# A change to a kernel

A Trainium2 kernel in Tile. Each change is traced through the code before it is run; then its result is given, and at the end why.

## The inputs

From the reference program:

~~~python
D_MODEL = 1024
BATCH = 1
SEQ = 1024
DEPTH = 1
N_META = 16
HEAD_DIM = 64
N_Q_HEADS = 8
N_KV_HEADS = 2
GQA_GROUP = N_Q_HEADS // N_KV_HEADS
ATTN_WIDTH = N_Q_HEADS * HEAD_DIM
KV_WIDTH = N_KV_HEADS * HEAD_DIM
WINDOW = 128
BLOCK = 128
CONV_WIDTH = D_MODEL // 2
CONV_TAPS = 31
N_BRANCHES = 2
REL_BUCKETS = 32
REL_MAX_DIST = 128
D_FF = 2816
FFN_TAPS = 3
LN_EPS = 1e-5
DEEPNORM_ALPHA = (2.0 * DEPTH) ** 0.25
DEEPNORM_BETA = (8.0 * DEPTH) ** -0.25
IN_COLS = ATTN_WIDTH + 2 * KV_WIDTH + 2 * CONV_WIDTH + N_BRANCHES * D_MODEL
kernel_name = "hybrid_conformer_swa_sink_gated"
_drawn_inputs = setup_inputs
def setup_inputs(seed: int = 0) -> dict:
    key = jax.random.key(seed)
    ks = jax.random.split(key, 24)
    def nrm(k, shape, s):
        return jax.random.normal(k, shape, jnp.float32) * s
    col_scale = jnp.ones((IN_COLS,), jnp.float32).at[
        ATTN_WIDTH + KV_WIDTH:ATTN_WIDTH + 2 * KV_WIDTH].set(DEEPNORM_BETA)
    return {
        "x": nrm(ks[0], (BATCH, SEQ, D_MODEL), 1.0),
        "meta_tokens": nrm(ks[1], (N_META, D_MODEL), 1.0),
        "in_ln_g": 1.0 + nrm(ks[2], (D_MODEL,), 0.02),
        "in_ln_b": nrm(ks[3], (D_MODEL,), 0.02),
        "rel_bias": nrm(ks[4], (REL_BUCKETS, N_Q_HEADS), 0.1),
        "w_in": nrm(ks[5], (DEPTH, D_MODEL, IN_COLS), D_MODEL ** -0.5) * col_scale,
        "b_in": nrm(ks[6], (DEPTH, IN_COLS), 0.01),
        "attn_sinks": nrm(ks[7], (DEPTH, N_Q_HEADS), 0.5),
        "w_attn_proj": nrm(ks[8], (DEPTH, ATTN_WIDTH, D_MODEL), ATTN_WIDTH ** -0.5 * DEEPNORM_BETA),
        "conv_dw": nrm(ks[9], (DEPTH, CONV_TAPS, CONV_WIDTH), CONV_TAPS ** -0.5),
        "conv_dw_b": nrm(ks[10], (DEPTH, CONV_WIDTH), 0.01),
        "conv_ln_g": 1.0 + nrm(ks[11], (DEPTH, CONV_WIDTH), 0.02),
        "conv_ln_b": nrm(ks[12], (DEPTH, CONV_WIDTH), 0.02),
        "w_conv_proj": nrm(ks[13], (DEPTH, CONV_WIDTH, D_MODEL), CONV_WIDTH ** -0.5 * DEEPNORM_BETA),
        "w_out": nrm(ks[14], (DEPTH, D_MODEL, D_MODEL), D_MODEL ** -0.5 * DEEPNORM_BETA),
        "ln1_g": 1.0 + nrm(ks[15], (DEPTH, D_MODEL), 0.02),
        "ln1_b": nrm(ks[16], (DEPTH, D_MODEL), 0.02),
        "ffn_w_up": nrm(ks[17], (DEPTH, D_MODEL, 2 * D_FF), D_MODEL ** -0.5 * DEEPNORM_BETA),
        "ffn_dw": nrm(ks[18], (DEPTH, FFN_TAPS, 2 * D_FF), FFN_TAPS ** -0.5),
        "ffn_dw_b": nrm(ks[19], (DEPTH, 2 * D_FF), 0.01),
        "ffn_w_down": nrm(ks[20], (DEPTH, D_FF, D_MODEL), D_FF ** -0.5 * DEEPNORM_BETA),
        "ln2_g": 1.0 + nrm(ks[21], (DEPTH, D_MODEL), 0.02),
        "ln2_b": nrm(ks[22], (DEPTH, D_MODEL), 0.02),
    }
def setup_inputs(seed=0):
    import zlib
    import numpy as np
    out = dict(_drawn_inputs(seed))
    spreads = {}
    factors = {'meta_tokens': 4.318,
     'in_ln_g': 2.769,
     'in_ln_b': 2.976,
     'rel_bias': 8.0,
     'b_in': 8.0,
     'attn_sinks': 64.0,
     'w_attn_proj': 3.868,
     'conv_dw_b': 25.983,
     'conv_ln_g': 62.82,
     'conv_ln_b': 64.0,
     'ln1_g': 7.747,
     'ln1_b': 7.767,
     'ffn_dw_b': 27.079,
     'ln2_g': 20.568,
     'ln2_b': 21.279}
    for name, (base, spread) in spreads.items():
        noise = np.random.default_rng([zlib.crc32(name.encode()), seed]).standard_normal(out[name].shape)
        drawn = base * np.exp(spread * noise) if base else spread * noise
        out[name] = __import__('jax').numpy.asarray(drawn.astype(out[name].dtype))
    for name, factor in factors.items():
        out[name] = (out[name] * factor).astype(out[name].dtype)
    return out
~~~

## The kernel

This version passes the check below. Parts that the changes do not touch are left out, as marked.

~~~python
from contextlib import ExitStack, contextmanager
import numpy as np
import concourse.bass as bass
import concourse.tile as tile
from concourse import mybir
from concourse._compat import with_exitstack
import concourse._compat as _compat
def _quiet(msg, *args, **kwargs):
    pass
_compat.warn_once_per_call_stack = _quiet
_compat.log.warn_once_per_call_stack = _quiet
try:
# ... lines 13 to 15 left out
F = mybir.dt.float32
R = mybir.dt.float32r
# ... lines 18 to 20 left out
P = 128
D = 1024
KC = D // P
NMETA = 16
S = 1024
# ... lines 26 to 28 left out
HD = 64
NH = 8
NKV = 2
# ... lines 32 to 37 left out
NB = S // P
# ... lines 39 to 58 left out
J_BAND, J_META, J_META0, J_METAQ, J_LEN = 0, 384, 400, 544, 564
def bias_table():
# ... lines 61 to 64 left out
    e = np.zeros((33, J_LEN), np.float32)
    for j in range(J_LEN):
# ... lines 67 to 79 left out
_W = (58 + 2 * KC, NH, 176, P, TAPS * CH)
COLS = [(sum(_W[:i]), sum(_W[:i + 1])) for i in range(len(_W))]
N_COLS = sum(_W)
@with_exitstack
def tile_hybrid_layer(
    ctx: ExitStack, tc: tile.TileContext,
    x, meta_tokens, cols_in, table_in, ln0_in, w_z, w_ab, w_out, ln1_in, w_up, w_down, ln2_in, out,
):
    nc = tc.nc
    PSUM = bass.MemoryType.PSUM
    def dram(ap, offset, dims):
        return bass.AP(tensor=ap.tensor, offset=ap.offset + offset, ap=[list(d) for d in dims])
    def load(o, i):
        return nc.sync.dma_start(out=o, in_=i)
    def store(o, i):
        return nc.scalar.dma_start(out=o, in_=i)
    def f32(ap):
        return ap.bitcast(F)
    def after(ins, first):
        tc.add_manual_dep(ins.ins, first.ins.name, mybir.DependencyInfo(
            mybir.DependencyClass.NoSync, mybir.DependencyReason.SCHED_ONLY), reason="order of work")
    @contextmanager
    def rank(p):
        saved = tc.cur_priority
        tc.cur_priority = p
        yield
        tc.cur_priority = saved
    const = ctx.enter_context(tc.tile_pool(name="const", bufs=1, side="left"))
    wraw_p = ctx.enter_context(tc.tile_pool(name="wraw", bufs=2, side="left"))
    wsp_p = ctx.enter_context(tc.tile_pool(name="wsp", bufs=2, side="left"))
    small = ctx.enter_context(tc.tile_pool(name="small", bufs=4, side="left"))
    const2 = ctx.enter_context(tc.tile_pool(name="const2", bufs=1, side="left"))
    constr = ctx.enter_context(tc.tile_pool(name="constr", bufs=1, side="right"))
    arena = ctx.enter_context(tc.tile_pool(name="arena", bufs=1, side="left"))
    dpool = ctx.enter_context(tc.tile_pool(name="scratch", bufs=1, space=bass.MemoryType.DRAM))
    FA = arena.tile([P, 6144], F, name="FA")
    RHC = arena.tile([P, KC * T], R, name="RHC")
    RHO = arena.tile([P, KC * T], R, name="RHO")
    OB = arena.tile([P, 4 * U], F, name="OB")
    v1d = dpool.tile([NH, J_LEN], F, name="v1d")
    vd = dpool.tile([P, NH, J_LEN], F, name="vd")
    kd = dpool.tile([P, T], F, name="kd")
    qd = dpool.tile([P, 2 * 4 * U], F, name="qd")
    rd = dpool.tile([NH, S], F, name="rd")
    sgd = dpool.tile([2, KC, P, U], F, name="sgd")
    h0d = dpool.tile([U, D], F, name="h0d")
    h1d = dpool.tile([S, D], F, name="h1d")
    fd = dpool.tile([FC, P, S], F, name="fd")
    td, sd = (dpool.tile([FH, P, 4 * 512], F, name=n) for n in ("td", "sd"))
    ps_stack = ExitStack()
    pat = ps_stack.enter_context(tc.tile_pool(name="pat", bufs=1, space=PSUM, reuse_waits="tile"))
    qsp_stack = ExitStack()
    qsp = qsp_stack.enter_context(tc.tile_pool(name="qsp", bufs=2, side="right", reuse_waits="tile"))
    start = ExitStack()
    sp = start.enter_context(tc.tile_pool(name="start", bufs=1, side="right", reuse_waits="tile"))
    eps = const2.tile([P, 1], F, name="eps")
    nsink = const2.tile([P, 2 * NH], F, name="nsink")[:, :NH]
    with rank(0):
        nc.vector.memset(eps, EPS)
        nc.scalar.activation(nsink[:, 0:1], eps, AF.Abs_reciprocal_sqrt)
    xm = sp.tile([P, D], F, name="xm")
    with rank(0):
        nc.gpsimd.memset(xm[32:64], 0.0)
        nc.gpsimd.memset(xm[64:96], 0.0)
    with rank(-1):
        for i in range(2):
            store(xm[i * NMETA:(i + 1) * NMETA], meta_tokens)
    xt = []
    def load_x(j):
        t = sp.tile([P, D], F, name=f"x{j}", tag="x", bufs=8)
        load(t, x[0, j * P:(j + 1) * P, :])
        xt.append(t)
    for j in range(NB):
        with rank((10, 11, 15, 17, 18, 20, 21, 22)[j]):
            load_x(j)
    tc.cur_priority = RK_START
    n_right, n_kept = COLS[2][0], COLS[-1][0]
    colr = constr.tile([P, n_right], F, name="colr")
    coll = const.tile([P, n_kept - n_right + 24], F, name="coll")[:, :n_kept - n_right]
    with rank(12):
        load(coll, cols_in[:, n_right:n_kept])
        load(colr, cols_in[:, :n_right])
    colA, sink = (colr[:, a:b] for a, b in COLS[:2])
# ... lines 163 to 171 stand in the diff
    b0col = lambda k: colA[:, 38 + k:39 + k]
    cdwb = lambda c: colA[:, 46 + c:47 + c]
    clng = lambda c: colA[:, 50 + c:51 + c]
    clnb = lambda c: colA[:, 54 + c:55 + c]
    g1col = lambda k: colA[:, 58 + k:59 + k]
    b1col = lambda k: colA[:, 66 + k:67 + k]
    ffw = lambda t, c: cff[:, t * 44 + c:t * 44 + c + 1]
    def ones_of(pool, behind=None, dtype=R):
        t = pool.tile([P, P], dtype, name="ones", tag="ones", bufs=1)
        if dtype is F:
            ins = nc.vector.memset(t, 1.0 / CW)
        else:
            ins = nc.vector.tensor_scalar(t, ident, 0.0, 1.0 / CW, OP.mult, OP.add)
        if behind is not None:
            after(ins, behind)
        return t
    ones = ones_of(sp, dtype=F)
    qb = const2.tile([P, 4], F, name="qb")
    half_ = constr.tile([P, 1], F, name="half")
    nc.vector.memset(half_, 0.5)
    def ln_stats(srcs, pool=None, tag="", bufs=4, behind=None, half_stats=None):
        pool = pool or small
        J = len(srcs)
        n = max(n for _, n in srcs)
        mv = pool.tile([P, J, 2], F, name="mv", tag="mv" + tag, bufs=bufs)
        if any(m < n for _, m in srcs):
            nc.vector.memset(mv, 1.0)
        for j, (src, m) in enumerate(srcs):
            st = half_stats or small.tile([P, 2, 6], F, name="st")
            for i in range(0 if half_stats is None else 2, 2):
                ins = nc.vector.bn_stats(st[:m, i, :], src[:, i * 512:(i + 1) * 512])
                if behind is not None:
                    after(ins, behind)
                    behind = None
            nc.vector.bn_aggr(mv[:m, j], st[:m].rearrange("p a b -> p (a b)"))
        sd = pool.tile([P, 2, J], F, name="sd", tag="sd" + tag, bufs=bufs)
        t_, r_ = (sd[:n, i] for i in range(2))
        var = mv[:n, :, 1]
        nc.scalar.activation(r_, var, AF.Abs_reciprocal_sqrt, bias=eps[:n], scale=1.0)
        nc.vector.scalar_tensor_tensor(t_, var, EPS, r_, OP.add, OP.mult)
        nc.vector.scalar_tensor_tensor(t_, t_, -0.5, r_, OP.mult, OP.mult)
        nc.vector.scalar_tensor_tensor(r_, t_, 1.5, r_, OP.add, OP.mult)
        return [(mv[:m, j, 0:1], r_[:m, j:j + 1]) for j, (_, m) in enumerate(srcs)]
    def h0(k, hl, a, b):
        o = k * ZA if a < ZA else KC * ZA + k * ZN - ZA
        return (RHO, RHC)[hl][:, o + a:o + b]
    gb = sp.tile([P, 2, D], F, name="gb")
    load(gb[:, :, :].rearrange("p a b -> p (a b)"), dram(ln0_in, 0, [[0, P], [1, 2 * D]]))
    gb_scaled = []
    def residual(src, mu, rs, n, first, dst):
        if not gb_scaled:
            gb_scaled.append(1)
            after(nc.vector.tensor_scalar(gb, gb, ALPHA, None, OP.mult), last_split[3])
        src = src[:n]
        nc.vector.scalar_tensor_tensor(src, src, mu[:n], gb[:n, 0], OP.subtract, OP.mult)
        nc.vector.scalar_tensor_tensor(src, src, rs[:n], gb[:n, 1], OP.mult, OP.add)
        load(dst, src[first:n])
    tc.cur_priority = RK_QKV
    def wraw(shape):
        return wraw_p.tile(shape, F, name="wr", tag="wr")
    def split(raw, hi, lo, behind=None):
        ins = nc.scalar.copy(hi, raw)
        if behind is not None:
            after(ins, behind)
        return nc.vector.tensor_tensor(lo, raw, f32(hi), OP.subtract)
    def chunks(t):
        return [t[:, o:o + D].rearrange("p (k c) -> p k c", k=KC) for o in W_AT]
    def wsp(dtype=R):
        return wsp_p.tile([P, W_LEN], dtype, name="w", tag="w")
    def wsp_flat(dtype=R):
        t = wsp(dtype)
        return [t[:, o:o + D] for o in W_FLAT]
    fills, cin_done, gate_mm, gate_last = [0], [], {}, []
    last_fill, last_split, z_last = [], [], []
    def weights(shape, fill):
        fills[0] += 1
        n = fills[0]
        own = n == 3
        raw = OB[:, 0:D].rearrange("p (k c) -> p k c", k=KC) if own else wraw(shape)
        with rank({1: 13, 2: 16, 3: 19, 4: 23}.get(n, RK_SPLIT)):
            last_fill.append(fill(raw))
        hi, lo = chunks(sp.tile([P, W_LEN], R, name="w3") if own else wsp())
        if n <= 3:
            return hi, lo, raw
        with rank(RK_SPLIT):
            last_split.append(split(raw, hi, lo))
            if n == 7:
                after(last_split[-1], cin_done[-1])
        return hi, lo
    def product(ps, terms, behind=None):
        n = len(terms)
        for i, (ah, al, bh, bl) in enumerate(terms):
            ins = nc.tensor.matmul(ps, al, bh, start=i == 0, stop=False)
            if i == 0 and behind is not None:
                after(ins, behind)
# ... lines 267 to 269 left out
    def z_group(wt, g, a, b, evac):
        hi, lo = wt
        ps = pat.tile([P, 512], F, name="ps_z", tag="mm", bufs=3)
        last = product(ps[:, :b - a], [(hi[:, k], lo[:, k], h0(k, 0, a, b), h0(k, 1, a, b)) for k in range(KC)],
                       z_last[-1] if z_last else None)
        z_last.append(last)
        with rank(RK_EVAC):
# ... lines 277 to 281 left out
    def in_cols(m):
        return lambda raw: load(raw, w_z[m])
# ... lines 284 to 290 left out
    def k_evac(g, a, b, ps):
        t = stage(b - a)
        nc.scalar.activation(t, ps, AF.Identity, bias=bcol(4), scale=1.0)
        store(kd[:, a:b], t)
# ... lines 295 to 299 left out
    def q_evac(r):
        def evac(g, a, b, ps):
# ... lines 302 to 306 left out
            for hl, (put, x) in enumerate(((store, f32(h)), (load, f32(l)))):
# ... lines 308 to 318 left out
    def in_order():
        done = []
        def put(ins):
            if done:
                after(ins, done[-1])
            done.append(ins)
            return ins
        return put, done
    (dv, dv_done), (ac, ac_done), (pe, pe_done) = (in_order() for _ in range(3))
    V = nc.vector
# ... lines 329 to 332 left out
    def stat(t, *js):
        J = len(tokens[t])
        if t not in norms:
            norms[t] = [sp.tile([P, J, 2], F, name=f"mv{t}")] + [sp.tile([P, J], F, name=f"{n}{t}") for n in "trm"]
        for j in js:
            x_, n = src_of(j)
            st_ = small.tile([P, 2, 6], F, name="st")
            for i in range(2):
                dv(V.bn_stats(st_[:n, i], x_[:, i * 512:(i + 1) * 512]))
            dv(V.bn_aggr(norms[t][0][:n, tokens[t].index(j)], st_[:n].rearrange("p a b -> p (a b)")))
    def scales():
        dv(V.tensor_scalar(qb, colA[:, 0:4], HD ** -0.5, None, OP.mult))
        dv(V.tensor_scalar(colA[:, 10:30], colA[:, 10:30], 0.5, None, OP.mult))
        dv(V.tensor_scalar(nsink, sink, -1.0, None, OP.mult))
    half_st = {}
    c15 = sp.tile([P, 1], F, name="c15")
    nc.vector.memset(c15, 1.5)
    def half_stat(t, j, i):
        if t not in norms:
            norms[t] = [sp.tile([P, len(tokens[t]), 2], F, name=f"mv{t}")] + [
                sp.tile([P, len(tokens[t])], F, name=f"{n}{t}") for n in "trm"]
        if i == 0:
            half_st[j] = small.tile([P, 2, 6], F, name="st")
        dv(V.bn_stats(half_st[j][:, i], xt[j][:, i * 512:(i + 1) * 512]))
        if i == 1:
            dv(V.bn_aggr(norms[t][0][:, tokens[t].index(j)], half_st[j][:, :].rearrange("p a b -> p (a b)")))
# ... lines 359 to 362 left out
    def newton(t):
        n = src_of(tokens[t][0])[1]
        mv, t_, r_, m_ = (x_[:n] for x_ in norms[t])
        stt = V.scalar_tensor_tensor
        dv(stt(t_, mv[:, :, 1], EPS, r_, OP.add, OP.mult))
        dv(stt(t_, t_, -0.5, r_, OP.mult, OP.mult))
        dv(stt(r_, t_, 1.5, r_, OP.add, OP.mult))
        dv(stt(m_, mv[:, :, 0], -1.0, r_, OP.mult, OP.mult))
# ... lines 371 to 382 left out
    def norm(t, j, on_dve, halves=(0, 512)):
        x_, n = src_of(j)
        i = tokens[t].index(j)
        mv, t_, r_, m_ = norms[t]
        if halves[0] == 0:
            xns[j] = sp.tile([P, D], F, name="xn", tag="xn", bufs=4) if j >= 0 else xm
        to = xns[j] if j >= 0 else xm[96:]
        for a in halves:
            if on_dve:
                dv(V.tensor_scalar(to[:, a:a + 512], x_[:, a:a + 512], r_[:n, i:i + 1], m_[:n, i:i + 1], OP.mult, OP.add))
            else:
                ac(nc.scalar.activation(to[:, a:a + 512], x_[:, a:a + 512], AF.Identity, bias=m_[:n, i:i + 1],
                                        scale=r_[:n, i:i + 1]))
        if halves[-1]:
            later.append((x_, mv[:n, i, 0:1], r_[:n, i:i + 1], n, j))
    GT = [(-1, 0, 1), (2, 3, 4), (5, 6, 7)]
    turned, tms = {}, {}
    def turns(g, *ks):
        n = len(GT[g])
        c = HG[g][1] - HG[g][0]
        at = {}
        for k in ks:
            at[k] = pat.tile([P, 512], F, name="ps_h0", tag="st"[k % 2], bufs=2)
            turned[g, k] = at[k][:, n * P - c:n * P]
        for tiles in (GT[g][:2], GT[g][2:]):
            for k in ks:
                for j in tiles:
                    i = GT[g].index(j)
                    pe(nc.tensor.transpose(at[k][:, i * P:(i + 1) * P], xns[j][:, k * P:(k + 1) * P], ident))
    def scaled(g, *ks):
        a, b = HG[g]
        for k in ks:
            tm = FA[:, 1044 + 272 * k:][:, :272] if g == 0 else sp.tile([P, 384], F, name="tm", tag="tm", bufs=5)
            ac(nc.scalar.activation(tm, turned[g, k], AF.Identity, bias=b0col(k), scale=g0col(k)))
            tms[g, k] = tm
    def high(g, *ks, on_dve=False):
        a, b = HG[g]
        for k in ks:
            if on_dve:
                dv(V.tensor_copy(h0(k, 0, a, b), tms[g, k]))
            else:
                ac(nc.scalar.copy(h0(k, 0, a, b), tms[g, k]))
    def low(g, *ks):
        a, b = HG[g]
        for k in ks:
            dv(V.tensor_tensor(h0(k, 1, a, b), tms[g, k], f32(h0(k, 0, a, b)), OP.subtract))
    def parts(g, *ks):
        for k in ks:
            high(g, k, on_dve=True)
            low(g, k)
    first = [weights([P, KC, P], in_cols(m)) for m in (4, 5, 0)]
    evacs0 = [k_evac, v_evac, q_evac(0)]
    def whigh(i):
        ac(nc.scalar.copy(first[i][0], first[i][2]))
    def wlow(i):
        hi, lo, raw = first[i]
        last_split.append(dv(V.tensor_tensor(lo, raw, f32(hi), OP.subtract)))
    sums0 = {}
    def span(i, g):
        a, b = HG[g]
        return (U0 if i == 2 and g == 0 else a), b
    def z_first(g, tiles, *ks, raw=False):
        for i in tiles:
            a, b = span(i, g)
            if ks[0] == 0:
                sums0[i] = pat.tile([P, 512], F, name="ps_z", tag="mm", bufs=3)[:, :b - a]
        for k in ks:
            for i in tiles:
                a, b = span(i, g)
                hi, lo, w = first[i]
                if raw:
                    pe(nc.tensor.matmul(sums0[i], w[:, k], tms[g, k][:, a - HG[g][0]:], start=k == 0, stop=k == KC - 1))
                    continue
                for j, (w, hl) in enumerate(((lo, 0), (hi, 0), (hi, 1))):
                    ins = nc.tensor.matmul(sums0[i], w[:, k], h0(k, hl, a, b), start=k + j == 0,
                                           stop=k == KC - 1 and j == 2)
                    if j == 0:
                        pe(ins)
                    pe_done.append(ins)
    def evac(g, *tiles):
        for i in tiles:
            a, b = span(i, g)
            with rank(RK_EVAC):
# ... lines 466 to 473 stand in the diff
    norm(0, -1, False, (0,))
    stat(1, 0)
    stat(1, 1)
    table(1)
    norm(0, -1, False, (512,))
    newton(1)
# ... lines 480 to 485 stand in the diff
    z_first(0, (0,), 0, raw=True)
    for k in range(4):
        scaled(0, k + 1)
        turns(0, k + 4)
        z_first(0, (0,), k + 1, raw=True)
    parts(0, 0)
    scaled(0, 5, 6, 7)
    z_first(0, (0,), 5, 6, 7, raw=True)
    evac(0, 0)
    stat(2, 3)
    stat(2, 4)
    table(2)
    whigh(1)
    z_first(0, (1,), *range(8), raw=True)
    evac(0, 1)
    newton(2)
    norm(2, 2, True)
    norm(2, 4, True)
    whigh(2)
    norm(2, 3, False)
    wlow(2)
    high(0, *range(1, 8))
    low(0, *range(1, 8))
    turns(1, 0, 1, 2, 3)
    scaled(1, 0, 1, 2, 3)
    z_first(0, (2,), *range(8))
    evac(0, 2)
    wlow(1)
    turns(1, 4, 5, 6, 7)
    stat(3, 5)
    high(1, 0, 1, 2, 3)
    low(1, 0, 1)
    scaled(1, 4)
    half_stat(3, 6, 0)
    low(1, 2)
    scaled(1, 5)
    high(1, 4)
    half_stat(3, 6, 1)
    low(1, 3)
    scaled(1, 6)
    high(1, 5)
    half_stat(3, 7, 0)
    low(1, 4)
    scaled(1, 7)
    high(1, 6, 7)
    half_stat(3, 7, 1)
    low(1, 5)
    table(3)
    low(1, 6, 7)
    whigh(0)
    wlow(0)
    newton(3)
    norm(3, 5, True)
    norm(3, 6, False)
    norm(3, 7, True)
    for k in range(8):
        z_first(1, (1, 2), k)
    evac(1, 1, 2)
    z_first(1, (0,), 0, 1, 2)
    turns(2, 0, 1, 2, 3)
    scaled(2, 0, 1, 2, 3)
    parts(2, 0, 1, 2, 3)
    z_first(1, (0,), 3, 4, 5)
    turns(2, 4, 5, 6, 7)
    scaled(2, 4, 5, 6, 7)
    parts(2, 4, 5, 6, 7)
    z_first(1, (0,), 6, 7)
    evac(1, 0)
    for i in range(3):
        z_first(2, (i,), *range(8))
# ... lines 556 to 566 stand in the diff
    tc.cur_priority = RK_RESID
    for src, mu, rs, n, j in later:
        if j >= 0:
            residual(src, mu, rs, n, 0, h0d[2 + j * P:2 + (j + 1) * P, :])
        else:
            residual(src, mu, rs, NMETA, U0, h0d[0:2, :])
    start.close()
    att = ExitStack()
    cp = att.enter_context(tc.tile_pool(name="cin", bufs=2, side="right", reuse_waits="tile"))
    cdw = cp.tile([P, TAPS * CH], F, name="cdw", tag="cdw", bufs=1)
    cdw_in = load(cdw, cols_in[:, n_kept:])
    ap = att.enter_context(tc.tile_pool(name="att", bufs=1, side="right", reuse_waits="tile"))
    Kx = [ap.tile([P, NB, 144], R, name=f"kx{g}") for g in range(NKV)]
    V = ap.tile([P, NB, NKV, 2, HD], R, name="v")
    vm = ap.tile([P, NKV, 2, HD], R, name="vm")
    pmTs = [ap.tile([P, 512], R, name=f"pmT{i}") for i in range(2)]
    bias = ap.tile([P, NH, 272], F, name="bias")
    bias0 = ap.tile([P, NH, 16], F, name="bias0")
    biasq = ap.tile([2, NH, 16], F, name="biasq")
    L8 = NH * J_LEN
    tc.cur_priority = RK_QKV + 1000
    acc = [FA[:, a:a + U] for a in (0, T, T + U, T + 2 * U)]
    def conv_chunk(c):
        sig = {}
        def g_evac(g, a, b, ps):
            sig[g] = stage(b - a)
            nc.scalar.activation(sig[g], ps, AF.Tanh, bias=bcol(10 + c), scale=0.5)
            nc.scalar.activation(sig[g], sig[g], AF.Identity, bias=half_, scale=0.5)
        gate_last.append(z_tile(in_cols(10 + c), ZG, g_evac, wt_c1 if c == 1 else None))
        cin = cp.tile([P, 16 + T], F, name="cin", tag="cin")
        nc.vector.memset(cin[:, 0:16], 0.0)
        def v_evac2(g, a, b, ps):
            cin_done.append(nc.vector.scalar_tensor_tensor(cin[:, 16 + a:16 + b], ps, bcol(6 + c), sig[g],
                                                           OP.add, OP.mult))
        z_tile(in_cols(6 + c), ZG, v_evac2)
        def taps():
            with rank(RK_CONV + c * 100):
                for j in range(TAPS):
                    wc = cdw[:, j * CH + c:j * CH + c + 1]
                    if j == 0:
                        nc.vector.tensor_scalar(acc[c], cin[:, j:j + U], wc, cdwb(c), OP.mult, OP.add)
                    else:
                        nc.vector.scalar_tensor_tensor(acc[c], cin[:, j:j + U], wc, acc[c], OP.mult, OP.add)
        return taps
    def gate_tile(i):
        b2, m = divmod(i, KC)
        def gate_evac(g, a, b, ps):
            t = stage(b - a)
            nc.scalar.activation(t, ps, AF.Tanh, bias=bcol(14 + i), scale=0.5)
            store(sgd[b2, m, :, a - U0:b - U0], t)
        gate_mm[i] = z_tile(in_cols(14 + i), TG, gate_evac)
    tc.cur_priority = RK_QKV + 2000
    ins = load(vd, dram(v1d, 0, [[0, P], [J_LEN, NH], [1, J_LEN]]))
    after(ins, last_fill[-1])
    after(ins, cdw_in)
    load(bias[:, :, 0:P], dram(vd, 127, [[L8 - 1, P], [J_LEN, NH], [1, P]]))
    load(bias[:, :, 144:272], dram(vd, 127 + P, [[L8 - 1, P], [J_LEN, NH], [1, P]]))
    load(bias[:, :, P:144], dram(vd, J_META, [[L8, P], [J_LEN, NH], [1, 16]]))
    load(bias0, dram(vd, J_META0 + 127, [[L8 - 1, P], [J_LEN, NH], [1, 16]]))
    load(biasq, dram(vd, J_METAQ + 1, [[L8 - 1, 2], [J_LEN, NH], [1, 16]]))
    tc.cur_priority = RK_QKV + 4000
    conv_chunk(1)()
    taps = conv_chunk(0)
    tc.cur_priority = RK_QKV + 5000
    cin8 = cin_done[-1]
    ones = ones_of(cp, cin8)
    vmT = ap.tile([P, 64], F, name="vmT")
    for t in (f32(vm[64:]), f32(pmTs[0][64:]), f32(pmTs[1][64:]), vmT):
        after(nc.vector.memset(t, 0.0), cin8)
    for g in range(NKV):
        kr = FA[:, T + U + g * T:T + U + (g + 1) * T]
        for h in range(2):
            load(kr[h * HD:(h + 1) * HD, :T], kd[g * HD:(g + 1) * HD, :])
        for lo in (0, 64):
            for o, i in ((Kx[g][lo:, :, 16:144], kr[lo:, 16:T].rearrange("p (n c) -> p n c", c=P)),
                         (Kx[g][lo:, :, 0:16], kr[lo:, 0:16].unsqueeze(1).to_broadcast([P - lo, NB, 16]))):
                if lo == 0:
                    ins = nc.vector.tensor_copy(o, i)
                else:
                    ins = nc.vector.tensor_tensor(o, i, f32(o), OP.subtract)
                after(ins, cin8)
# ... lines 648 to 652 left out
    ps = pat.tile([P, 512], F, name="ps_vm", tag="t", bufs=2)
    after(nc.tensor.transpose(ps[:64, :P], vmT, ident), q1[-1])
# ... lines 655 to 657 left out
    for q4 in range(2):
        ps = pat.tile([P, 512], F, name="ps_v4", tag="t", bufs=2)
        for i in range(4):
            c = NMETA + (q4 * 4 + i) * P
            after(nc.tensor.transpose(ps[:, i * P:(i + 1) * P], vT[:, c:c + P], ident), q1[-1])
        src = ps[:, :].rearrange("p (n g d) -> p n g d", g=2, d=HD)
        for g in range(NKV):
            hi, lo = (V[:, q4 * 4:q4 * 4 + 4, g, i] for i in range(2))
# ... lines 666 to 670 left out
    def load_q(g, i):
        n = P if i else P + 2
        t = ap.tile([P, 8 * (P + 2)], R, name="qt", tag="qt", bufs=3)[:, :8 * n]
        for h in range(2):
            load(f32(t[h * HD:(h + 1) * HD]), dram(qd, g * HD * 8 * U + q_at(i), [[8 * U, HD], [1, 8 * n]]))
# ... lines 676 to 680 left out
    ps = pat.tile([P, 512], F, name="ps_s2", tag="t", bufs=2)
    for h in range(NH):
# ... lines 683 to 685 left out
        if h == 0:
            after(ins, gate_mm[0][-1])
        nc.tensor.matmul(o, q0[g][1][:, r, 0:2], Kx[g][:, 0, 0:16], start=False, stop=True)
    s2 = ap.tile([2, NH, 16], F, name="s2")
    nc.vector.tensor_tensor(s2, ps[:2, :P].rearrange("p (h m) -> p h m", m=16), biasq, OP.add)
    m2 = ap.tile([2, 4, NH], F, name="m2")
    nc.vector.tensor_reduce(m2[:, 0], s2, AX.X, OP.max)
    nc.vector.scalar_tensor_tensor(m2[:, 0], m2[:, 0], -1.0, nsink[:2], OP.mult, OP.min)
    nc.vector.tensor_tensor(s2, s2, m2[:, 0].unsqueeze(2).to_broadcast([2, NH, 16]), OP.add)
# ... lines 695 to 700 left out
    nc.vector.tensor_tensor(s2, s2, m2[:, 3].unsqueeze(2).to_broadcast([2, NH, 16]), OP.mult)
# ... lines 702 to 705 left out
    def meta_turned(pm, n):
        ps = pat.tile([P, 512], F, name="ps_pm", tag="t", bufs=2)
        for r in range(4):
            nc.tensor.transpose(ps[:64, r * P:(r + 1) * P], pm[:, r, :], ident)
        pmTs.append(pmTs.pop(0))
# ... lines 711 to 723 left out
    after(nc.vector.memset(pm, 0.0), cin_done[-1])
    for g in range(NKV):
        pm_split(pm, 2, g, s2[:, g * 4:(g + 1) * 4, :])
    ps = pat.tile([P, 512], F, name="ps_o", tag="o", bufs=1)
# ... lines 728 to 731 left out
    rall = ap.tile([P, NB, NH], F, name="rall")
    def weights_out(blocks):
        a, n = blocks[0], len(blocks) * NH
        ps = pat.tile([P, 512], F, name="ps_r", tag="t", bufs=2)
# ... lines 736 to 738 left out
        store(dram(rd, a * P, [[P, len(blocks)], [S, NH], [1, P]]), t[:n])
    for i in range(NB):
# ... lines 741 to 745 left out
        for g in range(NKV):
# ... lines 747 to 752 left out
            for r in range(4):
                ps = pat.tile([P, 512], F, name="ps_s", tag="s", bufs=2)
# ... lines 755 to 775 left out
            for c, kb in bands:
                ps = pat.tile([P, 512], F, name="ps_t", tag="t", bufs=2)
# ... lines 778 to 783 left out
                pts.append((g, kb, ph, pl))
        pmT = meta_turned(pm, P)
        for g in range(NKV):
            po = pat.tile([P, 512], F, name="ps_o", tag="o", bufs=1)
            mine = [t[1:] for t in pts if t[0] == g]
            for j, (kb, ph, pl) in enumerate(mine):
                nc.tensor.matmul(po, lhs_v(V[:, kb, g]), ph, start=j == 0, stop=False)
                nc.tensor.matmul(po, lhs_v(V[:, kb, g]), pl, start=False, stop=False)
# ... lines 792 to 797 left out
    for o in order:
# ... lines 799 to 802 left out
        if o == "c3":
            csum = cp.tile([P, 16 + T], F, name="csum", tag="cin")[:, :U]
            with rank(RK_EVAC):
# ... lines 806 to 812 left out
    for g, (a, b) in enumerate(UG):
        with rank(RK_EVAC):
            means[g] = pat.tile([P, 512], F, name="ps_m", tag="st"[g % 2], bufs=2)
            ins = nc.tensor.matmul(means[g][:, :b - a], ones, ch[:, a:b], start=True, stop=False)
            after(ins, gate_mm[10][0])
# ... lines 818 to 837 left out
    def pin(ins):
        if pinned:
            after(ins, pinned[-1])
        pinned.append(ins)
# ... lines 842 to 847 left out
    def cln_var(g):
# ... lines 849 to 859 left out
        sums[g] = pat.tile([P, 512], F, name="ps_m", tag="st"[g % 2], bufs=2)
        nc.tensor.matmul(sums[g][:, :n], ones, hi, start=True, stop=False)
        nc.tensor.matmul(sums[g][:, :n], ones, lo, start=False, stop=True)
    def cln_rstd(g):
        n = UG[g][1] - UG[g][0]
        pv_, r_, t_ = sums[g][:, :n], temp(n), temp(n)
        roots.append(nc.scalar.activation(r_, pv_, AF.Abs_reciprocal_sqrt, bias=eps, scale=1.0))
# ... lines 867 to 871 left out
    def cln_scale(g):
        a, b = UG[g]
        for c in range(CH):
            y = acc[c][:, a:b]
            pin(dve.tensor_tensor(y, y, rstd[g], OP.mult))
            silus.append(nc.scalar.activation(y, y, AF.Silu, bias=clnb(c), scale=clng(c)))
# ... lines 878 to 893 left out
    with rank(RK_EVAC):
        for r in range(4):
            for g in range(NKV):
                load(inverse[r][g * HD:(g + 1) * HD], dram(rd, (g * 4 + r) * S, [[0, HD], [1, S]]))
# ... lines 898 to 906 left out
    for ins in silus:
        after(ins, roots[2])
# ... lines 909 to 939 left out
    def prep_wo(k, raw=None, behind=None):
# ... lines 941 to 946 left out
        if raw is None:
            raw = wraw([P, D])
            load(raw, w_out_v[k])
# ... lines 950 to 963 left out
    for m in range(KC):
        hi, lo = weights([P, KC, P], lambda raw: load(raw, w_ab[m]))
        def branch(i, g, tag, bufs):
            a, b = PG[g]
            ps = pat.tile([P, 512], F, name="ps_p", tag=tag, bufs=bufs)
# ... lines 969 to 972 left out
        def merge(g, psa, psb):
            a, b = PG[g]
            n = b - a
            with rank(RK_EVAC):
                t = gslot()[:, :, :n]
                ins = load(t, dram(sgd, m * P * U + a, [[U, P], [KC * P * U, 2], [1, n]]))
# ... lines 979 to 991 left out
        if m < KC - 1:
            for g in range(4):
                last_gate, last_act = merge(g, branch(0, g, "mm", 3), branch(1, g, "t", 2))
        else:
            pa = [branch(0, g, "mm", 3) if g < 3 else branch(0, g, "s", 2) for g in range(4)]
            for g in range(4):
                last_gate, last_act = merge(g, pa[g], branch(1, g, "t", 2))
        if m in (2, 3):
            raw = (FA[:, 4112:5136], OB[:, 3072:4096])[m - 2]
            load(raw, w_out_v[m + 2])
            prep_wo(m + 2, raw, last_act)
        if m < 4:
            early.append(FA[:, E_AT[m]:E_AT[m] + 1024])
            after(load(early[m], w_out_v[m]), last_gate)
# ... lines 1006 to 1027 left out
    def line(ins):
        if lined:
            after(ins, lined[-1])
        lined.append(ins)
# ... lines 1032 to 1036 left out
    def bsplit(sub, q, src, cs=slice(None)):
        with rank(RK_SUMS):
# ... lines 1039 to 1041 left out
            if (sub, q) in ((0, BT2), (0, BT4), (0, BT1), (0, BT3)):
                if high:
                    after(ins, high[-1])
                high.append(ins)
            line(nc.vector.tensor_tensor(lo, src, f32(hi), OP.subtract))
    def bsub(out, x, y, cs=slice(None)):
        with rank(RK_SUMS):
# ... lines 1049 to 1069 left out
    def out_rows(i, between=(), work=()):
        n, u = (P, 2 + i * P) if i >= 0 else (2, 0)
        if n == P:
# ... lines 1073 to 1075 left out
            load(whole, h0d[u:u + n, :])
# ... lines 1077 to 1083 left out
        for half in range(2):
            hs = slice(half * 512, half * 512 + 512)
            ps = pat.tile([P, 512], F, name="ps_w", tag="mm", bufs=3)
            if n == P:
                last = product(ps, [(mixed(i, k, 0), mixed(i, k, 1), wo[k][0][:, hs], wo[k][1][:, hs])
                                    for k in order], turned)
                with rank(RK_TURN):
# ... lines 1091 to 1103 left out
        if n < P:
            q = FA[:4, 0:1024]
            load(q[0:2], h0d[0:2, :])
            nc.vector.tensor_tensor(r, r, q[0:2], OP.add)
            load(q[0:2], whole[2:4])
            nc.vector.tensor_tensor(r, r, q[0:2], OP.add)
        with rank(RK_TURN):
# ... lines 1111 to 1114 left out
        if n == P:
            load(h1d[u - 2:u - 2 + P, :], r)
        return whole, n, ins
    def turn(i, r, n, ins, banks=None, behind=None, upper=False):
        with rank(RK_TURN):
            for j, k0 in enumerate((4, 0) if upper else (0, 4)):
                ps = banks[j] if banks else pat.tile([P, 512], F, name="ps_h", tag="s", bufs=2)
                for k in range(4):
                    ins = nc.tensor.transpose(ps[:, k * P:(k + 1) * P], r[:, (k0 + k) * P:(k0 + k + 1) * P], ident)
                    if behind:
                        after(ins, behind[-1])
                        behind.append(ins)
# ... lines 1127 to 1143 left out
    def wsplit(src):
# ... lines 1145 to 1155 left out
        elif ring_next[0] <= 10:
            after(ins, formed[0])
        return hi, lo
    def w_rows(c):
        raws = [wraw([P, D]) for _ in range(2)]
        for m, raw in zip((FC + c, c), raws):
            load(raw, w_up[m].rearrange("p k c -> p (k c)"))
# ... lines 1163 to 1189 left out
    def w_ahead(n):
        while len(w_ready) < n:
# ... lines 1192 to 1194 left out
            w_ready.append(w)
    def w_first(n):
        with rank(RK_SUMS):
            w_ahead(n)
    def edges():
        for h in range(2):
            with rank(RK_TURN):
# ... lines 1202 to 1208 left out
    for i in (3, -1, 7, 2, 6, 0, 4, 1, 5):
# ... lines 1210 to 1214 left out
        if i == 7:
            ahead.append(two)
# ... lines 1217 to 1248 left out
    def f_out(c, h, gate, t):
        nc.vector.tensor_tensor(t, t, gate, OP.mult)
        f_stores.append(load(fd[c, :, h * 512:(h + 1) * 512], t))
# ... lines 1252 to 1258 left out
    def sums_load(i):
        t, j = SM[i], i % FH
        for h in range(2):
            after(load(t[h], (w_dn_v if i < FH else fd)[j + h * FH]),
                  loads[-1] if loads else f_stores[-1])
    def sums_form(i, behind=None):
# ... lines 1265 to 1278 left out
        after(ins, behind)
        for h in range(2):
            load((td if i < FH else sd)[j, :, h * 1024:(h + 1) * 1024], t[h])
# ... lines 1282 to 1284 left out
    for c in range(FC):
        V4, X, Z, Y = (pup.tile([P, 1024], F, name=n, tag=n) for n in ("pw", "px", "pz", "py"))
        passes = ((1,), (0,)) if c == 0 else ((0, 1),)
        for subs in passes:
# ... lines 1289 to 1293 left out
            def prod(q, bank, first):
# ... lines 1295 to 1299 left out
                for sub in subs:
                    o = bank[:, 254 + SUB[sub][0]:254 + SUB[sub][1]]
                    for k in range(4):
                        ks = slice(k * P, (k + 1) * P)
                        for j, (x, hl) in enumerate(((ah, 0), (ah, 1), (al, 0))):
                            ins = nc.tensor.matmul(o, x[:, ks], bmat(sub, q, hl, k), start=first and k + j == 0,
                                                   stop=k == 3 and j == 2, skip_group_check=not first)
                            if k + j == 0 and last_mm:
                                after(ins, last_mm[-1])
                    last_mm.append(ins)
            def tt(*x):
                with rank(RK_CHAIN):
                    return nc.vector.tensor_tensor(*x)
            def copy(*x):
                with rank(RK_CHAIN):
                    copied.append(nc.scalar.copy(*x))
# ... lines 1316 to 1323 left out
            if not last:
# ... lines 1325 to 1328 left out
                formed.append(lined[-1])
# ... lines 1330 to 1370 left out
    def operand_load(i, src, j, n, raws, places):
# ... lines 1372 to 1375 left out
        ins = load(raw.rearrange("p (n c) -> p n c", c=512), src(j, n))
        after(ins, loads[-1] if loads else f_stores[-5])
        loads.append(ins)
        return raw, n, places[i % len(places)]
    def operand(raw, n, at):
# ... lines 1381 to 1383 left out
        los.append(nc.vector.tensor_tensor(lo, raw, f32(hi), OP.subtract))
        if len(los) > 1:
            after(los[-1], evacs.pop() if evacs else los[-2])
        return hi, lo
    def down_operands():
# ... lines 1389 to 1393 left out
        def begin(i, f, w, j, n):
            ready.append((operand_load(i, f, j, n, F_RAW, F_AT), operand_load(i, w, j, n, W_RAW, W_DN)))
# ... lines 1396 to 1415 left out
    with rank(RK_SPLIT):
        d_ahead()
    def down(banks, first, done, by_tile=0, same=False):
# ... lines 1419 to 1433 left out
        for i in range(4):
            if last:
                mms(i, last, n == 0, True)
            with rank(RK_EVAC):
                ins = done(i)
        if same:
            evacs.append(ins)
# ... lines 1441 to 1447 left out
    def gain_rows(i):
        for t in range(2):
            after(load(gains[2 * i + t], dram((ln1_in, ln2_in)[i], t * D, [[0, P], [1, D]])), loads[-1])
        if i == 0:
            nc.vector.tensor_scalar(b1, b1, ALPHA, None, OP.mult)
    def residual_row(i, half):
# ... lines 1454 to 1458 left out
        after(load(r, h1d[i * P:(i + 1) * P, hs]), loads[-1])
        after(nc.vector.scalar_tensor_tensor(r, r, ALPHA, g1[:, hs], OP.mult, OP.mult), los[-1])
        nc.vector.tensor_tensor(r, r, b1[:, hs], OP.add)
    def do(f, *x):
        extra.append(lambda: f(*x))
# ... lines 1464 to 1482 left out
    def norm_out(t):
        r, (g2, b2_) = rows[t], gains[2:]
        (mu, rs), = ln_stats([(r, P)], half_stats=stats[t])
        for half in range(2):
# ... lines 1487 to 1490 left out
            load(out[0, t * P:(t + 1) * P, hs], a)
# ... lines 1492 to 1506 left out
def packed(i):
    def by_channel(*vs):
        return np.concatenate([np.reshape(v, (-1, P)) for v in vs]).T
    def heads(a):
        n = a.shape[1:]
        return a.reshape((NKV, NH // NKV, HD) + n).swapaxes(0, 1).reshape((CW,) + n)
# ... lines 1513 to 1517 left out
    cols = np.concatenate([
        by_channel(heads(b_in[:CW]), b_in[CW:], i["in_ln_g"], i["in_ln_b"], i["conv_dw_b"], i["conv_ln_g"],
                   i["conv_ln_b"], i["ln1_g"][0], i["ln1_b"][0]),
        np.broadcast_to(i["attn_sinks"], (P, NH)), by_channel(i["ffn_dw"], i["ffn_dw_b"]), np.eye(P, dtype=np.float32),
        by_channel(i["conv_dw"])], axis=1)
    rel = np.concatenate([i["rel_bias"], np.full((1, NH), NEG, np.float32)])
# ... lines 1524 to 1534 left out
def kernel(**inputs):
# ... lines 1536 to 1539 left out
    for name, a in packed(inputs).items():
        a = np.ascontiguousarray(a)
        arrays[f"in_{name}_dram"] = a
        args.append(nc.dram_tensor(f"in_{name}_dram", a.shape, mybir.dt.from_np(a.dtype), kind="ExternalInput").ap())
    args.append(nc.dram_tensor("out_0_dram", (1, S, D), F, kind="ExternalOutput").ap())
# ... lines 1545 to 1548 left out
~~~

## The check

Each version is built for the chip and then run in the instruction-level simulator with its race detector on. The run must end, and the outputs must be finite and agree with the reference within bounds. A version can fail by a data race, a semaphore race, a deadlock, NaN or inf, wrong values, a read of memory that it has not written, or a refusal by the build. The simulator fills memory that was never written with NaN and refuses most reads of bytes that still belong to an earlier tile. Tile gives a tile its slot at its first write; tiles of one tag take their slots in the order in which the code first writes them, while other ready work may be reordered; a deadlock over slots is found when the kernel is built.

## Change 1, to the kernel above

~~~diff
--- before.py
+++ after.py
@@ -163,9 +163,9 @@
     cff, ident = (coll[:, a - n_right:b - n_right] for a, b in COLS[2:-1])
     tab = sp.tile([P, J_LEN + NH], F, name="tab")
     with rank(0):
-        nc.gpsimd.memset(tab, 0.0)
-    with rank(25):
-        load(tab[:33], table_in)
+        nc.vector.memset(tab, 0.0)
+    with rank(1):
+        store(tab[:33], table_in)
     def bcol(m):
         return colA[:, m:m + 1]
     g0col = lambda k: colA[:, 30 + k:31 + k]
@@ -466,8 +466,14 @@
                 evacs0[i](g, a, b, sums0[i])
     tc.cur_priority = RK_START
     warm = pat.tile([P, 512], F, name="ps_w", tag="o")
-    for i in range(20):
+    for i in range(16):
         pe(nc.tensor.matmul(warm[:, :P], ones, ones, start=True, stop=True))
+    ps_v = []
+    vrow = sp.tile([P, J_LEN + 104], F, name="vrow")[:NH, :J_LEN]
+    for a, b in ((0, 400), (400, J_LEN)):
+        ps = pat.tile([P, 512], F, name="ps_v", tag="o" if a == 0 else "mm", bufs=1 if a == 0 else 3)
+        pe(nc.tensor.matmul(ps[:NH, :b - a], tab[:, J_LEN:], tab[:, a:b], start=True, stop=True))
+        ps_v.append((a, b, ps))
     stat(0, -1)
     table(0)
     newton_act(0)
@@ -480,6 +486,7 @@
     norm(1, 0, True)
     norm(1, 1, False)
     scales()
+    dv(V.tensor_copy(vrow[:, 400:], ps_v[1][2][:NH, :J_LEN - 400]))
     turns(0, 0, 1, 2, 3)
     stat(2, 2)
     scaled(0, 0)
@@ -556,11 +563,7 @@
         evac(2, i)
     first_nm = dv_done[-1]
     tc.cur_priority = RK_RESID + 1000
-    vrow = sp.tile([P, J_LEN + 104], F, name="vrow")[:NH, :J_LEN]
-    for a, b in ((0, 400), (400, J_LEN)):
-        ps = pat.tile([P, 512], F, name="ps_v", tag="o" if a == 0 else "t", bufs=1 if a == 0 else 2)
-        after(nc.tensor.matmul(ps[:NH, :b - a], tab[:, J_LEN:], tab[:, a:b], start=True, stop=True), pe_done[-1])
-        after(nc.vector.tensor_copy(vrow[:, a:b], ps[:NH, :b - a]), first_nm)
+    after(nc.vector.tensor_copy(vrow[:, 0:400], ps_v[0][2][:NH, :400]), first_nm)
     load(v1d, vrow)
     tc.cur_priority = RK_QKV + 3000
     wt_c1 = weights([P, KC, P], in_cols(11))
~~~

### Trace

1. The diff, hunk by hunk.
 - `tab` ([128, 572] fp32, pool `start`): the zeroing goes from GpSimd to VectorE. The load of rows 0..32 goes from the SP queue at rank 25 to the ACT queue at rank 1.
 - Warm-up matmuls drop from 20 to 16. Two table matmuls now follow them in the `pe` chain, writing `ps_v[0]` (tag "o") and `ps_v[1]` (tag "mm", formerly "t"). `vrow` is created here.
 - After `scales()`, a `dv` copy writes `vrow[:, 400:]`.
 - At the end, only the copy of `vrow[:, 0:400]` stays behind `first_nm`, followed by `load(v1d, vrow)`.

2. Bytes of `tab`. `nc.vector.memset(tab, 0.0)` covers all 128 partitions and 572 columns, and `store(tab[:33], table_in)` then overwrites rows 0..32. `store` is `nc.scalar.dma_start(out=o, in_=i)`, so despite its name it writes SBUF here; its arguments are (destination, source), as in `store(xm[...], meta_tokens)`. Could the DMA land before the memset? Both write the same tile, so this is a WAW that Tile orders with a semaphore. It is a plain copy with no dtype cast or accumulate, so the ACT queue is legal; the Trainium skill's DMA page ties cast and accumulate to GpSimd. Rows 33..127 stay zero, so the K=128 contraction adds nothing from them.

3. Does the ACT or DVE order form a cycle around that DMA? The tab memset waits on nothing. It is outside the `dv` chain and has rank 0. The DMA's only data wait is on that memset. Ahead of it on ACT are the two meta token DMAs at rank -1 and the `nsink` activation at rank 0, which reads `eps` from another free memset. The `xm[32:64]` and `xm[64:96]` memsets remain on GpSimd and do not touch `tab`. Every edge runs forward.

4. Matmul operands. The stationary operand is `tab[:, J_LEN:]`, columns 564..571, hence 8 output partitions. The moving operands are columns 0..399 and 400..563, so N is 400 and 164. Outputs take 1600 and 656 bytes per partition, each within one 2 KiB bank. Both operands are fp32, as `tab` is declared, and each product is one matmul with `start=True, stop=True`, so no earlier has_written bits enter. The expressions equal the removed ones; only the time moves. The RAW on the tab DMA is tracked.

5. Tag "o", one slot. `warm` has no explicit `bufs`, so the pool value 1 applies, agreeing with `bufs=1` on `ps_v[0]`. Warm matmuls 0, 1, ..., 15 write `warm[:, :P]`; nothing reads it, so its release follows the last of them. `ps_v[0]` is then written by the same engine, behind it in the `pe` chain. The Trainium skill's TensorE page states that matmuls start and complete in program order. Next, the slot stays taken until the `vrow[:, 0:400]` copy after `first_nm`. Does a printed line need "o" in between? Transposes use "s"/"t" via `"st"[k % 2]`, and z sums use "mm". The next "o" is `ps_o` in the attention part, written in code after that copy, whose own prerequisites are all start-phase work. No wait loops back.

6. Tag "mm", three slots; suspicion: does the extra tile starve the z groups?
 - First trips: `ps_v[1]` takes slot 0, `sums0[0]` of group 0 slot 1, `sums0[1]` slot 2. First writes follow code order, since the table matmul sits before `z_first` in the chain.
 - Middle trip: `sums0[2]` of group 0 is the fourth tile. It needs a freed slot: `ps_v[1]` is freed by the copy after `scales()`, and `evac(0, 0)` frees another. Both stand earlier in the code.
 - Afterwards the tag behaves as three free slots: group 1 tiles 1 and 2 need the evacuations of `sums0[0]` and `sums0[1]`, and group 1 tile 0 needs another earlier evacuation.
 - Last trips: the group 2 loop writes one tile and evacuates it each time.
 No slot wait points to later work.

7. Can the chained copy deadlock? Before it in `dv` stand stats, `newton(1)`, `norm(1, 0, True)` and `scales()`. These need x tiles, activations and `colA`/`sink`, not any matmul result printed before that point. The copy waits for the second table matmul. In `pe` that matmul has only the 16 warm ones and the first table matmul before it; these need `ones`, `tab` and PSUM slots. `turns(0, ...)` comes afterwards and may wait on norms already preceding the copy in `dv` or sitting on ACT. Thus PE does not need the copy before producing its input. The bodies of `table` and `newton_act` are left out; the calls printed before the copy come before any transposed data exist.

8. Is the copy itself right? `vrow[:, 400:]` is [8, 164], because `vrow` was cut to `[:NH, :J_LEN]`. The source `ps_v[1][2][:NH, :J_LEN - 400]` is also [8, 164], with tuple index 2 being the tile. VectorE may read PSUM and write SBUF, fp32 both sides. `V` is still `nc.vector` here; it becomes the value tile only after `start.close()`.

9. Does `vrow` share memory with another live tile? It has its own default tag in `start` with bufs=1, and no printed tile in that pool is named `vrow`. Its size of 668 fp32 columns is unchanged, so no space sum arises. An earlier first write only lengthens its life within the pool, which closes after the v1d load is traced.

10. Final read. `load(v1d, vrow)` reads [8, 564]: columns 400..563 from the early copy, 0..399 from the late one. Both are tracked RAW edges to the SP DMA. `ps_v[0]` is intact until then per step 5. `vd` is loaded from `v1d` later as a tracked DRAM dependency. `first_nm` remains `dv_done[-1]` after the same loops, and that NoSync edge stays on VectorE, the copy's own engine.

11. PSUM banks. Tags remain mm 3, s 2, t 2, o 1: eight banks. While VectorE reads the `ps_v[1]` bank, PE writes other slots; the bank is reused only by `sums0[2]`, whose first write waits on the tile release. The same-bank pair is therefore ordered. Tag "t" loses one late tile, so its later users gain freedom only.

12. Forecast: no fault follows from the printed lines. The riskiest new access is `ps_v[1]` in the three-slot "mm" tag during the first z groups. It is closed by `dv(V.tensor_copy(vrow[:, 400:], ...))`, standing before the fourth "mm" tile, on operands that depend only on the warm-up and tab load. The version is expected to pass, with residual doubt in the omitted bodies.

Verdict before the run: it passes the check (chance of passing: 90 in 100).

### Result

The version passed the check. It also gave the right result on a Trainium2 chip.

## Why change 1 passed

A near version deadlocked:

~~~text
DeadlockException: Deadlock detected!
Tile wr_695 (needed by I-696, InstDMACopy from kernel.py::93) is waiting for a slot of tag 'wr' (without tag= or offset=, a tile's tag is its name) of pool 'wraw' (bufs=2); all of that tag's slots are held by wr_143, wr_146.
Tile ps_h0_219 (needed by I-226, InstMatmult from kernel.py::411) is waiting for a slot of tag 't' of pool 'pat' (bufs=2); all of that tag's slots are held by ps_h0_217, ps_v_170.
If the tiles on a line above must be live at the same time, raise bufs= for their tag or give some of them another tag.
  line 1548, in kernel: with tile.TileContext(nc, schedule_with_timeline_sim=True) as tc:
~~~

From that version to this one:

~~~diff
--- before.py
+++ after.py
@@ -470,6 +470,7 @@
         pe(nc.tensor.matmul(warm[:, :P], ones, ones, start=True, stop=True))
     ps_v = []
+    vrow = sp.tile([P, J_LEN + 104], F, name="vrow")[:NH, :J_LEN]
     for a, b in ((0, 400), (400, J_LEN)):
-        ps = pat.tile([P, 512], F, name="ps_v", tag="o" if a == 0 else "t", bufs=1 if a == 0 else 2)
+        ps = pat.tile([P, 512], F, name="ps_v", tag="o" if a == 0 else "mm", bufs=1 if a == 0 else 3)
         pe(nc.tensor.matmul(ps[:NH, :b - a], tab[:, J_LEN:], tab[:, a:b], start=True, stop=True))
         ps_v.append((a, b, ps))
@@ -486,4 +487,5 @@
     norm(1, 1, False)
     scales()
+    dv(V.tensor_copy(vrow[:, 400:], ps_v[1][2][:NH, :J_LEN - 400]))
     turns(0, 0, 1, 2, 3)
     stat(2, 2)
@@ -562,7 +564,5 @@
     first_nm = dv_done[-1]
     tc.cur_priority = RK_RESID + 1000
-    vrow = sp.tile([P, J_LEN + 104], F, name="vrow")[:NH, :J_LEN]
-    for a, b, ps in ps_v:
-        after(nc.vector.tensor_copy(vrow[:, a:b], ps[:NH, :b - a]), first_nm)
+    after(nc.vector.tensor_copy(vrow[:, 0:400], ps_v[0][2][:NH, :400]), first_nm)
     load(v1d, vrow)
     tc.cur_priority = RK_QKV + 3000
~~~

The risk was a PSUM tile that stays live across the start phase. In the near version `ps_v[1]` took tag "t", and its copy ran `after(..., first_nm)`, where `first_nm = dv_done[-1]` is the last of the `dv` chain. `turns(0, 0, 1, 2, 3)` needs both "t" slots at once, for k = 1 and k = 3. Its first pass transposes tiles -1 and 0 for all four k, and tile 1 comes only afterwards in the `pe` chain, so k = 1 cannot be released before k = 3 is written. The message names this: `ps_h0_219` waits while `ps_h0_217` and `ps_v_170` hold "t". The later vector work needs those transposes, so `first_nm` never arrives. The `wr_695` line is likely a consequence.

The passing version uses "mm". There `ps_v[1]`, `sums0[0]` and `sums0[1]` fit three slots, and `dv(V.tensor_copy(vrow[:, 400:], ...))` after `scales()` releases the first, before `sums0[2]` needs a place. That copy needs no transpose. `ps_v[0]` may stay until `first_nm`, since no printed start-phase tile after it uses "o".

The trace in hindsight. The forecast was right. Step 6, with step 7, decided it: the "mm" slot count, and a copy that depends on no later PE work. Step 5 settled the long hold of "o".

Step 11 is false in "the bank is reused only by `sums0[2]`": six later `ps_z` tiles of the start phase (three of group 1, three of group 2) rotate through the same three slots, so others can take that bank too; the tile releases still order them. Step 11 also noted the lighter load on "t" without seeing that "t" must have both slots free for `turns`.

Step 7 rested on left-out bodies of `table` and `newton_act`; the pass settles that doubt for the build, the simulator and the chip run reported.

To carry over. When a matmul into PSUM moves earlier while its evacuation stays late, count how many tiles of its tag the intervening code needs live at once, and check that the freeing copy does not depend on any of them.
